# A change to a kernel

A Trainium2 kernel in Tile. Each change is traced through the code before it is run; then its result is given, and at the end why.

## The inputs

From the reference program:

~~~python
D_MODEL = 1024
BATCH = 1
SEQ = 512
DEPTH = 2
GRID_W = 64
CTX_LEN = 256
HEAD_DIM = 64
N_Q_HEADS = 8
N_KV_HEADS = 2
ATTN_WIDTH = N_Q_HEADS * HEAD_DIM
KV_WIDTH = 2 * N_KV_HEADS * HEAD_DIM
CONV_CH = D_MODEL - ATTN_WIDTH
CONF_K = 31
ROPE_AXIS_DIM = HEAD_DIM // 2
ROPE_THETA = 10000.0
Q_BLOCK = 128
EVEN_IN = ATTN_WIDTH + KV_WIDTH + 2 * CONV_CH
SC_K = 3
N_EXPERTS = 16
EC_CAPACITY = 2
EXPERT_FF = 1024
N_MOD = 6
EPS = 1e-6
N_EVEN = (DEPTH + 1) // 2
N_ODD = DEPTH // 2
kernel_name = "hybrid_attn_conformer_shortconv_ec_moe_dit"
_drawn_inputs = setup_inputs
def setup_inputs(seed: int = 0) -> dict:
    key = jax.random.key(seed)
    ks = iter(jax.random.split(key, 32))
    def nrm(shape, s):
        return jax.random.normal(next(ks), shape, jnp.float32) * s
    def gain(shape):
        return 1.0 + nrm(shape, 0.1)
    L, D, E, F = DEPTH, D_MODEL, N_EXPERTS, EXPERT_FF
    return {
        "x": nrm((BATCH, SEQ, D), 1.0),
        "c": nrm((BATCH, D), 1.0),
        "ctx": nrm((BATCH, CTX_LEN, D), 1.0),
        "c_ctx": nrm((D,), 1.0),
        "ada_w": nrm((L, D, N_MOD * D), 0.5 * D ** -0.5),
        "ada_b": nrm((L, N_MOD * D), 0.1),
        "norm1_g": gain((L, D)),
        "norm2_g": gain((L, D)),
        "ev_w_in": nrm((N_EVEN, D, EVEN_IN), D ** -0.5),
        "ev_q_g": gain((N_EVEN, HEAD_DIM)),
        "ev_k_g": gain((N_EVEN, HEAD_DIM)),
        "ev_conv_w": nrm((N_EVEN, CONF_K, CONV_CH), CONF_K ** -0.5),
        "ev_conv_b": nrm((N_EVEN, CONV_CH), 0.02),
        "ev_ln_g": gain((N_EVEN, CONV_CH)),
        "ev_ln_b": nrm((N_EVEN, CONV_CH), 0.02),
        "ev_w_out": nrm((N_EVEN, ATTN_WIDTH + CONV_CH, D), (ATTN_WIDTH + CONV_CH) ** -0.5),
        "sc_w_in": nrm((N_ODD, D, 3 * D), D ** -0.5),
        "sc_conv_w": nrm((N_ODD, SC_K, D), SC_K ** -0.5),
        "sc_w_out": nrm((N_ODD, D, D), D ** -0.5),
        "moe_w_r": nrm((L, D, E), D ** -0.5),
        "moe_w_gate": nrm((L, E, D, F), D ** -0.5),
        "moe_w_up": nrm((L, E, D, F), D ** -0.5),
        "moe_w_down": nrm((L, E, F, D), F ** -0.5),
        "final_g": gain((D,)),
    }
def setup_inputs(seed=0):
    import zlib
    import numpy as np
    out = dict(_drawn_inputs(seed))
    spreads = {}
    factors = {'ctx': 5.438,
     'ev_q_g': 8.0,
     'ev_k_g': 8.0,
     'ev_conv_b': 8.0,
     'ev_ln_g': 2.944,
     'ev_ln_b': 8.0}
    for name, (base, spread) in spreads.items():
        noise = np.random.default_rng([zlib.crc32(name.encode()), seed]).standard_normal(out[name].shape)
        drawn = base * np.exp(spread * noise) if base else spread * noise
        out[name] = jnp.asarray(drawn.astype(out[name].dtype))
    for name, factor in factors.items():
        out[name] = (out[name] * factor).astype(out[name].dtype)
    return out
~~~

## The kernel

This version passes the check below. Parts that the changes do not touch are left out, as marked.

~~~python
from contextlib import ExitStack
import concourse.bass as bass
import concourse.tile as tile
from concourse import mybir
from concourse.masks import make_identity
from concourse._compat import with_exitstack
F32 = mybir.dt.float32
BF16 = mybir.dt.bfloat16
F32R = mybir.dt.float32r
I32 = mybir.dt.int32
U32 = mybir.dt.uint32
AF = mybir.ActivationFunctionType
OP = mybir.AluOpType
AX = mybir.AxisListType
D = 1024
S = 512
KD = D // 128
NT = S // 128
NCTX = 2
NE = 16
EPS = 1e-6
TAPS = 31
GATE = (1, 3, 9, 13)
SCHED = {"order": (
# ... lines 25 to 45 left out
def backbone(ctx, tc, x, c, cx, c_ctx, ada_w, ada_b, norm1_g, norm2_g, ev_w_in, ev_q_g, ev_k_g,
# ... lines 47 to 51 left out
    keep = ctx.enter_context(tc.tile_pool(name="keep", bufs=1))
    ringp = ctx.enter_context(tc.tile_pool(name="ringp", bufs=5))
    bigp = ctx.enter_context(tc.tile_pool(name="bigp", bufs=9))
    wp = ctx.enter_context(tc.tile_pool(name="wp", bufs=3))
    tp = ctx.enter_context(tc.tile_pool(name="tp", bufs=11))
    pp = ctx.enter_context(tc.tile_pool(name="pp", bufs=5))
    sp = ctx.enter_context(tc.tile_pool(name="sp", bufs=4))
    psum = ctx.enter_context(tc.tile_pool(name="psum", bufs=1, space=bass.MemoryType.PSUM))
    dramp = ctx.enter_context(tc.tile_pool(name="dramp", bufs=1, space=bass.MemoryType.DRAM))
    cnt = [0]
    def nm(p):
        cnt[0] += 1
        return f"{p}{cnt[0]}"
    def T(shape, dt=F32):
        return tp.tile(shape, dt, tag="t", name=nm("t"))
    def BIG(shape, dt=F32):
        return bigp.tile(shape, dt, tag="big", name=nm("big"))
    def W(shape, dt=F32):
        return wp.tile(shape, dt, tag="w", name=nm("w"))
    def P3(shape, dt=F32):
        return pp.tile(shape, dt, tag="p", name=nm("p"))
    def C4(shape, dt=F32):
        return tp.tile(shape, dt, tag="t", name=nm("t"))
    def RING(shape):
        return ringp.tile(shape, F32, tag="ring", name=nm("ring"))
    slots = [0]
    def SLOT(shape):
        i = slots[0]
        slots[0] += 1
        j = (i if i < 2 else i - 2 if i < 18 else i - 3) % 16
        return BIG(shape) if i == 18 or j >= 8 else RING(shape) if j < 5 else W(shape)
    def PA(shape):
        return psum.tile(shape, F32, tag="pa", name=nm("pa"), bufs=2)
    def PB(shape):
        return psum.tile(shape, F32, tag="pb", name=nm("pb"), bufs=4)
    def SM(shape, dt=F32, tag="sm", bufs=14):
        return sp.tile(shape, dt, tag=tag, name=nm("sm"), bufs=bufs)
    def K(shape, name, dt=F32):
        return keep.tile(shape, dt, tag=name, name=name)
    def bcast_rows(src, n):
        return bass.AP(tensor=src.tensor, offset=src.offset, ap=[[0, 128], [1, n]])
    early = RING([128, 2048])
    used = [0]
    def EARLY(*dims):
        n = 1
        for d in dims:
            n *= d
        a = early[:, used[0]:used[0] + n]
        used[0] += n
        if len(dims) == 1:
            return a
        names = "abc"[:len(dims)]
        return a.rearrange(f"p ({' '.join(names)}) -> p {' '.join(names)}", **dict(zip(names, dims)))
    hall = K([128, NT, D], "hall")
    h = [hall[:, t] for t in range(NT)]
    for t in range(NT):
        nc.sync.dma_start(h[t], x[0, t * 128:(t + 1) * 128, :])
    va = T([128, 128])
    act.dma_start(va[0:96], ada_b.rearrange("l (j p) -> (l j) p", p=128))
    act.dma_start(va[96:112], norm1_g.rearrange("l (j p) -> (l j) p", p=128))
    act.dma_start(va[112:128], norm2_g.rearrange("l (j p) -> (l j) p", p=128))
    vb = T([128, 128])
    act.dma_start(vb[36:44], c.rearrange("l (j p) -> (l j) p", p=128))
    act.dma_start(vb[44:52], c_ctx.rearrange("(j p) -> j p", p=128))
    act.dma_start(vb[0:4], ev_conv_b.rearrange("l (j p) -> (l j) p", p=128))
    act.dma_start(vb[4:8], ev_ln_g.rearrange("l (j p) -> (l j) p", p=128))
    act.dma_start(vb[8:12], ev_ln_b.rearrange("l (j p) -> (l j) p", p=128))
    act.dma_start(vb[12:36], sc_conv_w.rearrange("l k (j p) -> (l k j) p", p=128))
    vc = T([128, 128])
    act.dma_start(vc[0:124], ev_conv_w.rearrange("l k (j p) -> (l k j) p", p=128))
    qkg = EARLY(128)
    pool.dma_start(qkg[:, 0:64], bcast_rows(ev_q_g, 64))
    pool.dma_start(qkg[:, 64:128], bcast_rows(ev_k_g, 64))
    cst = EARLY(2, NT, 32)
    pool.dma_start(cst[:, 0], rope_cos.rearrange("(t p) f -> p t f", p=128))
    pool.dma_start(cst[:, 1], rope_sin.rearrange("(t p) f -> p t f", p=128))
    wr = K([128, 2, KD, NE], "wr")
    for l in range(2):
        pool.dma_start(wr[:, l], moe_w_r[l].rearrange("(k p) e -> p k e", p=128))
    wra = K([128, KD, 32], "wra")
    pool.memset(wra, 0.0)
    ident = K([128, 128], "ident")
    make_identity(nc, ident)
    ones = K([128, 128], "ones")
    dve.memset(ones, 1.0)
    sel = K([128, 2], "sel")
    dve.memset(sel, 0.0)
    for j in range(4):
        dve.memset(sel[32 * j:32 * j + 1, 0:1], 1.0)
    G5 = K([128, D], "G5")
    iota = K([128, 128], "iota")
    pool.iota(iota, pattern=[[1, 128]], base=0, channel_multiplier=0, allow_small_or_imprecise_dtypes=True)
    rid = K([128, NT, 2], "rid")
    pool.iota(rid[:, :, 1], pattern=[[128, NT]], base=0, channel_multiplier=1, allow_small_or_imprecise_dtypes=True)
    pidx = K([128, 1], "pidx")
    pool.iota(pidx, pattern=[[0, 1]], base=0, channel_multiplier=1, allow_small_or_imprecise_dtypes=True)
    tri = K([128, 128], "tri", BF16)
    dve.tensor_scalar(tri, iota, pidx, None, op0=OP.is_ge)
    ones16 = K([128, 128], "ones16", BF16)
    dve.memset(ones16, 1.0)
    def vec_T(src, n, dst):
        p = PB([128, 128])
        pe.transpose(p[:, 0:n], src[0:n, :], ident[0:n, 0:n])
        dve.tensor_copy(dst, p[:, 0:n])
        return dst
    vbT = vec_T(vb, 52, K([128, 52], "vbT"))
    vaT = vec_T(va, 128, K([128, 128], "vaT"))
    vcT = vec_T(vc, 124, EARLY(124))
    csil = EARLY(KD, 32)
    dve.memset(csil, 0.0)
    cs0 = K([128, KD], "cs0")
    act.activation(cs0, vbT[:, 36:44], AF.Silu)
    act.activation(csil[:, :, 0], vbT[:, 36:44], AF.Silu)
    act.activation(csil[:, :, 1], vbT[:, 44:52], AF.Silu)
    mT = [[K([128, 48], f"mT{l}{b}") for b in range(2)] for l in range(2)]
    def ada_finish(l, r, ps):
        st = T([128, 4, 128])
        act.copy(st, ps.rearrange("p (a b) -> p a b", b=128))
        pt = PB([128, 4, 4, 32])
        for cb in range(4):
            pe.transpose(pt[:, cb], st[:, cb, :], ident)
        for b in range(2 if l == 0 and r == 0 else 1):
            dve.tensor_tensor(
                mT[l][b][:, r * 16:(r + 1) * 16].rearrange("p (g a) -> p a g", a=4),
                pt[:, :, :, b],
                vaT[:, l * 48 + r * 16:l * 48 + (r + 1) * 16].rearrange("p (g a) -> p a g", a=4),
                op=OP.add)
    def ada_chunk(l, r, k):
        w = RING([128, 2048])
        nc.sync.dma_start(w, ada_w[l, k * 128:(k + 1) * 128, r * 2048:(r + 1) * 2048])
        return w
# ... lines 183 to 200 left out
    def ada_steps(jobs, ahead):
        ws = {}
        ps = None
        for i, (l, r, k) in enumerate(jobs):
            for n in range(i, min(i + ahead + 1, len(jobs))):
                if n not in ws:
                    ws[n] = ada_chunk(*jobs[n])
            w = ws.pop(i)
            if k == 0:
                ps = PB([128, 512])
            for g in range(4):
                pe.matmul(ps[32 * g:32 * g + 32, :], csil[:, k, :], w[:, g * 512:(g + 1) * 512],
                          start=(k == 0), stop=(k == KD - 1), tile_position=(0, 32 * g))
            if k == KD - 1:
                ada_finish(l, r, ps)
            yield
    def mod_scale(l, b, g0, s0, name):
        a = K([128, KD], name)
        dve.scalar_tensor_tensor(a, mT[l][b][:, s0 * 8:s0 * 8 + 8], 1.0, vaT[:, g0:g0 + 8],
                                 op0=OP.add, op1=OP.mult)
        return a
    def diag4(col):
        dg = T([128, 4, 128])
        dve.tensor_tensor(dg, ident[:, None, :].to_broadcast([128, 4, 128]),
                          col[:, :, None].to_broadcast([128, 4, 128]), op=OP.mult)
        return dg
    def diag_rows(dg):
        p = PB([128, 512])
        pe.matmul(p, ones, dg.rearrange("p a b -> p (a b)"), start=True, stop=True)
        return p
    def row_bcast(col, dst):
        for half in range(2):
            act.copy(dst[half], diag_rows(diag4(col[:, half * 4:half * 4 + 4])))
    def gate_steps(l, G2):
        dg = [diag4(mT[l][0][:, 16 + half * 4:20 + half * 4]) for half in range(2)]
        yield
        for half in range(2):
            G2.append(C4([128, 512]))
            act.copy(G2[half], diag_rows(dg[half]))
        yield
    def by_pairs(a):
        q = min(128, a.shape[1] // 2)
        return a.rearrange("p (g q b) -> p g b q", b=2, q=q)
    def router_steps(l, got):
        a2 = mod_scale(l, 0, 112 + l * 8, 4, f"a2_{l}")
        sh2 = mT[l][0][:, 24:32]
        for k in range(KD):
            pool.tensor_scalar(wra[:, k, 0:NE], wr[:, l, k], a2[:, k:k + 1], None, op0=OP.mult)
# ... lines 249 to 253 left out
        pc = PB([128, NE])
        pe.matmul(pc, ones, ws, start=True, stop=True)
        cb = SM([128, NE])
        dve.tensor_copy(cb, pc)
        pq = PB([128, 2, 2, KD // 2])
        for i, v in enumerate((a2, sh2)):
            for kb in range(2):
                for half in range(2):
                    pe.matmul(pq[64 * half:64 * half + 64, i, kb], by_pairs(ident)[:, 0, kb, :],
                              v.rearrange("p (g b) -> p b g", b=2)[:, half], start=True, stop=True,
                              tile_position=(0, 64 * half))
        av = K([128, 2, KD // 2, 2], "av")
        dve.tensor_copy(av.rearrange("p i g b -> p i b g"), pq)
        got += [av[:, 0].rearrange("p g b -> p (g b)"), av[:, 1].rearrange("p g b -> p (g b)"), cb]
        yield
    def newton_steps(v, ss, inv, n, got):
        dve.tensor_scalar(v, ss, inv, EPS, op0=OP.mult, op1=OP.add)
        ii = SM([128, n], I32, tag=f"nt{n}", bufs=4)
        dve.tensor_scalar(ii, v.bitcast(I32), 1, None, op0=OP.logical_shift_right)
        yield
        y = SM([128, n], tag=f"nt{n}", bufs=4)
        dve.tensor_scalar(y.bitcast(I32), ii, -1.0, float(0x5F3759DF), op0=OP.mult, op1=OP.add)
        dve.tensor_scalar(v, v, -0.5, None, op0=OP.mult)
        t = SM([128, n], tag=f"nt{n}", bufs=4)
        for _ in range(3):
            dve.tensor_tensor(t, y, y, op=OP.mult)
            dve.tensor_tensor(t, t, v, op=OP.mult)
            yield
            dve.scalar_tensor_tensor(y, t, 1.5, y, op0=OP.add, op1=OP.mult)
        got.append(y)
    def newton(v, ss, inv, n):
        got = []
        for _ in newton_steps(v, ss, inv, n, got):
            pass
        return got[0]
    def sum_squares(tiles):
        ss = SM([128, len(tiles)])
        for i, a in enumerate(tiles):
            junk = PA([128, D])
            act.activation(junk, a, AF.Square, accum_out=ss[:, i:i + 1])
        return ss
    def rstd_steps(ss, n, got):
        yield from newton_steps(SM([128, n], tag=f"nt{n}", bufs=4), ss, 1.0 / D, n, got)
    def halves_rstd_steps(ss, tiles, got):
        n = len(tiles)
        s2 = SM([128, n])
        ts_ = slice(tiles[0], tiles[0] + n)
        dve.tensor_tensor(s2, ss[:, 0, ts_], ss[:, 1, ts_], op=OP.add)
        yield from rstd_steps(s2, n, got)
    def diag_of(rstd, dg):
        n = rstd.shape[1]
        dve.tensor_tensor(dg[:, 0:n], ident[:, None, :].to_broadcast([128, n, 128]),
                          rstd[:, :, None].to_broadcast([128, n, 128]), op=OP.mult)
    def rstd_diag(tiles, dg):
        n = len(tiles)
        diag_of(newton(SM([128, n], tag=f"nt{n}", bufs=4), sum_squares(tiles), 1.0 / D, n), dg)
        return dg
    def split(hi, lo, src):
        act.copy(hi, src)
        pool.tensor_tensor(lo, src, hi.bitcast(F32), op=OP.subtract)
    def flip(xr, dg, n, k, p, t0=0):
        for t in range(t0, n):
            pe.matmul(p[:, t * 128:(t + 1) * 128], xr[t][:, k * 128:(k + 1) * 128], dg[:, t], start=True, stop=True)
        return p
    def modulate(src, a, sh, hi, lo, hook=None, ks=range(KD), lag=2):
        for k in ks:
            p = src(k)
            f = T([128, p.shape[1]])
            act.activation(f, p, AF.Identity, scale=a[:, k:k + 1], bias=sh[:, k:k + 1])
            dve.tensor_copy(hi(k), f)
            (pool if k % 2 else dve).tensor_tensor(lo(k), f, hi(k).bitcast(F32), op=OP.subtract)
            if hook and k >= lag:
                hook(k - lag)
        if hook:
            for k in range(KD - lag, KD):
                hook(k)
    def mm3(o, terms, first=True, last=True):
        n = len(terms)
        for i, (ah, al, bh, bl) in enumerate(terms):
            pe.matmul(o, ah, bh, start=first and i == 0, stop=False)
            pe.matmul(o, ah, bl, start=False, stop=False)
            pe.matmul(o, al, bh, start=False, stop=last and i == n - 1)
    def load_piece(src, c0, slot=None):
        w = (slot or RING)([128, KD, 256])
        nc.sync.dma_start(w, src[:, c0:c0 + 256].rearrange("(k p) n -> p k n", p=128))
        return w
    def split_cols(w, j):
        hl = W([128, 2, KD, 128], F32R)
        split(hl[:, 0], hl[:, 1], w[:, :, j * 128:(j + 1) * 128])
        return hl[:, 0], hl[:, 1]
    def split_rows(w, kh):
        hl = W([128, 2, 4, 256], F32R)
        split(hl[:, 0], hl[:, 1], w[:, kh * 4:(kh + 1) * 4, :])
        return hl[:, 0], hl[:, 1]
    def run_units(units, ahead=2, done=None):
        done = done or {}
        for i in range(min(ahead, len(units))):
            if i not in done:
                done[i] = units[i][0]()
        for i, (_, run) in enumerate(units):
            if i + ahead < len(units):
                done[i + ahead] = units[i + ahead][0]()
            run(done.pop(i))
    def chan_mm(p, w, Hh, Hl, mid=None):
        for kh in range(2):
            mm3(p, [(w[0][:, k], w[1][:, k], Hh[k], Hl[k]) for k in range(kh * 4, kh * 4 + 4)],
                first=(kh == 0), last=(kh == 1))
            if kh == 0 and mid:
                mid()
    def tok_mm(p, w, kh, Zh, Zl, n, first, last):
        for k in range(4):
            for t in range(n):
                ts_ = slice(t * 128, (t + 1) * 128)
                z = kh * 4 + k
                mm3(p[:, t], [(Zh[z][:, ts_], Zl[z][:, ts_], w[0][:, k], w[1][:, k])],
                    first=(first and k == 0 and t % 2 == 0), last=(last and k == 3 and t % 2 == 1))
    dg0 = rstd_diag(h, T([128, NT, 128]))
    xT = [BIG([128, 4, S]) for _ in range(2)]
    for i, _ in enumerate(ada_steps([(0, 0, k) for k in range(KD)], 0)):
        for k in {3: (0, 1), 4: (2, 3), 5: (4, 5), 6: (6, 7)}.get(i, ()):
            (act.copy if k % 2 else dve.tensor_copy)(xT[k // 4][:, k % 4], flip(h, dg0, NT, k, PB([128, S])))
    adas = ada_steps([(0, r, k) for r in (1, 2) for k in range(KD)] + [(1, 0, k) for k in range(KD)], 2)
    def fill(n):
        for _ in range(n):
            next(adas, None)
    a1 = mod_scale(0, 0, 96, 1, "a1_0")
    ac = mod_scale(0, 1, 96, 1, "ac_0")
    win = ev_w_in[0]
    pu0 = load_piece(win, 768, BIG)
    pg0 = load_piece(win, 1280, BIG)
    hc = BIG([128, 2, D])
    nc.sync.dma_start(hc, cx[0].rearrange("(t p) d -> p t d", p=128))
    hch = [hc[:, t] for t in range(NCTX)]
    hnh = [BIG([128, 4, S], F32R) for _ in range(2)]
    hnl = [BIG([128, 4, S], F32R) for _ in range(2)]
    Hh = [hnh[k // 4][:, k % 4] for k in range(KD)]
    Hl = [hnl[k // 4][:, k % 4] for k in range(KD)]
    raws = {"u0": pu0, "g0": pg0}
    first = {}
    def first_mm(p, w):
        def f(k):
            mm3(p, [(w[0][:, k], w[1][:, k], Hh[k], Hl[k])], first=(k == 0), last=(k == KD - 1))
        return f
    first[0] = split_cols(raws["u0"], 0)
    first_p = PB([128, S])
    modulate(lambda k: xT[k // 4][:, k % 4], a1, mT[0][0][:, 0:8], lambda k: Hh[k], lambda k: Hl[k], first_mm(first_p, first[0]))
    gpads = [None] * 4
    accs = [None] * 4
    pair = {}
    MID = TAPS // 2
    rest = [k for k in range(TAPS) if k not in (MID, MID - 1)]
    def tap(j, i):
        gp = gpads[j]
        if i == 0:
            pair[j] = [T([128, S]), T([128, S])]
            accs[j] = pair[j][0]
            dve.tensor_scalar(pair[j][0], gp, vcT[:, MID * 4 + j:MID * 4 + j + 1], vbT[:, j:j + 1], op0=OP.mult,
                              op1=OP.add)
            dve.memset(pair[j][1][:, 0:1], 0.0)
            dve.tensor_scalar(pair[j][1][:, 1:S], gp[:, 0:S - 1], vcT[:, MID * 4 - 4 + j:MID * 4 - 3 + j], None,
                              op0=OP.mult)
        elif i < TAPS - 1:
            k = rest[i - 1]
            a, b = max(0, MID - k), min(S, S + MID - k)
            acc = pair[j][i % 2][:, a:b]
            dve.scalar_tensor_tensor(acc, gp[:, a + k - MID:b + k - MID], vcT[:, k * 4 + j:k * 4 + j + 1], acc,
                                     op0=OP.mult, op1=OP.add)
        else:
            dve.tensor_tensor(pair[j][0], pair[j][0], pair[j][1], op=OP.add)
    ev = {}
    def E(name, after, fn):
        ev[name] = (after, fn)
    for j in range(4):
        for i in range(0, TAPS, 2):
            E(f"tp{j}.{i // 2}", [f"tp{j}.{i // 2 - 1}" if i else f"u{GATE[j]}"],
              lambda j=j, i=i: [tap(j, n_) for n_ in range(i, min(i + 2, TAPS))])
    for i in range(24):
        E(f"fl{i}", [f"fl{i - 1}"] if i else [], lambda: fill(1))
    qt = BIG([128, NT, 512])
    kvt = BIG([128, NT + NCTX, 256])
    ck = {}
    def load(name, c0):
        raws[name] = load_piece(win, c0)
    for i, (n_, c0) in enumerate((("kv", 512), ("q0", 0), ("u1", 1024), ("g1", 1536), ("q1", 256))):
        E(f"L{n_}", [], lambda n_=n_, c0=c0: load(n_, c0))
    def glu_units(j):
        def run_u(w):
            if j == 0:
                ck["u"] = first_p
                return
            ck["u"] = PB([128, S])
            chan_mm(ck["u"], w, Hh, Hl)
        def run_g(w):
            psg = PB([128, S])
            chan_mm(psg, w, Hh, Hl)
            sg = T([128, S])
            act.activation(sg, psg, AF.Sigmoid)
            gpads[j] = T([128, S])
            dve.tensor_tensor(gpads[j], ck["u"], sg, op=OP.mult)
        return [(lambda: split_cols(raws[f"u{j // 2}"], j % 2), run_u),
                (lambda: split_cols(raws[f"g{j // 2}"], j % 2), run_g)]
    def ctx_prep():
        ck["d"] = rstd_diag(hch, BIG([128, NCTX, 128]))
        ck["h"] = BIG([128, KD, 256], F32R)
        ck["l"] = BIG([128, KD, 256], F32R)
    def ctx_flip(k):
        modulate(lambda k: flip(hch, ck["d"], NCTX, k, PB([128, 256])), ac, mT[0][1][:, 0:8], lambda k: ck["h"][:, k], lambda k: ck["l"][:, k], ks=[k])
    E("cx", [], ctx_prep)
    for k in range(KD):
        E(f"cf{k}", ["cx"], lambda k=k: ctx_flip(k))
    def kv_unit(kh):
        def run(w):
            if kh == 0:
                ck["p"] = PA([128, NT, 256])
                ck["c"] = PA([128, NCTX, 256])
            tok_mm(ck["p"], w, kh, Hh, Hl, NT, kh == 0, kh == 1)
            tok_mm(ck["c"], w, kh, [ck["h"][:, k] for k in range(KD)], [ck["l"][:, k] for k in range(KD)], NCTX,
                   kh == 0, kh == 1)
            if kh == 1:
                act.copy(kvt[:, 0:NT], ck["p"])
                act.copy(kvt[:, NT:NT + NCTX], ck["c"])
        return (lambda: split_rows(raws["kv"], kh), run)
    def q_unit(i, kh):
        def run(w):
            if kh == 0:
                ck["p"] = PA([128, NT, 256])
            tok_mm(ck["p"], w, kh, Hh, Hl, NT, kh == 0, kh == 1)
            if kh == 1:
                act.copy(qt[:, :, i * 256:(i + 1) * 256], ck["p"])
        return (lambda: split_rows(raws[f"q{i}"], kh), run)
    rs = {}
    def head_rstd(tag, srcs, nhead):
        n = len(srcs) * nhead
        ss = SM([128, n], tag=f"ss{tag}", bufs=1)
        for t, a in enumerate(srcs):
            sq = T([128, nhead, 64])
            act.activation(sq, a.rearrange("p (a b) -> p a b", b=64), AF.Square)
            dve.tensor_reduce(ss[:, t * nhead:(t + 1) * nhead], sq, axis=AX.X, op=OP.add)
        vv = SM([128, n], tag=f"nt{tag}", bufs=1)
        rs[tag] = SM([128, n], tag=f"rs{tag}", bufs=1)
        dve.tensor_copy(rs[tag], newton(vv, ss, 1.0 / 64, n))
    def k_stats():
        head_rstd("k", [kvt[:, t, 0:128] for t in range(NT + NCTX)], 2)
    def q_stats(half):
        head_rstd(f"q{half}", [qt[:, t, half * 256:(half + 1) * 256] for t in range(NT)], 4)
    tabs = []
    def rope_tables():
        for i in range(2):
            tb = G5[:, i * 512:(i + 1) * 512].rearrange("p (a b c) -> p a b c", a=4, b=NT)
            g1 = qkg[:, i * 64:i * 64 + 32]
            g2 = qkg[:, i * 64 + 32:i * 64 + 64]
            for n_, (cs, g) in enumerate(((0, g1), (1, g2), (0, g2), (1, g1))):
                pool.tensor_tensor(tb[:, n_], cst[:, cs], g[:, None, :].to_broadcast([128, NT, 32]), op=OP.mult)
            tabs.append(tb)
    def rope(x1, x2, tb, u, d1, d2):
        pool.tensor_tensor(u[0], x1, tb[0], op=OP.mult)
        pool.tensor_tensor(u[1], x2, tb[1], op=OP.mult)
        pool.tensor_tensor(u[2], x2, tb[2], op=OP.mult)
        pool.tensor_tensor(u[3], x1, tb[3], op=OP.mult)
        pool.tensor_tensor(d1, u[0], u[1], op=OP.subtract)
        pool.tensor_tensor(d2, u[2], u[3], op=OP.add)
    kab = [BIG([128, 2048], F32R) for _ in range(2)]
    KA, KB = [b[:, 0:1536].rearrange("p (a b) -> p a b", a=2) for b in kab]
    KZ = [kab[1][:, 1536:2048], kab[0][:, 1536:1792]]
    def next_head():
        for z, ks_ in zip(KZ, (slice(0, S), slice(S, NK * 128))):
            dve.tensor_copy(z[0:64], KB[0:64, 1, ks_].bitcast(F32))
    dve.tensor_copy(KB[64:128], ones[64:128, 0:1][:, :, None].to_broadcast([64, 2, (NT + NCTX) * 128]))
    QT = [BIG([128, 4, S], F32R) for _ in range(2)]
    NK = NT + NCTX
    kk = {}
    def k_prep():
        kn = kk["n"] = P3([128, NK, 2, 64])
        dve.tensor_tensor(kn, kvt[:, :, 0:128].rearrange("p t (a b) -> p t a b", b=64),
                          rs["k"].rearrange("p (t a) -> p t a", a=2)[:, :, :, None].to_broadcast([128, NK, 2, 64]),
                          op=OP.mult)
        kr = kk["r"] = P3([128, NK, 2, 64])
        dve.tensor_tensor(kr[:, NT:].rearrange("p t a b -> p (t a) b"), kn[:, NT:].rearrange("p t a b -> p (t a) b"),
                          qkg[:, 64:128][:, None, :].to_broadcast([128, 2 * NCTX, 64]), op=OP.mult)
    def no_rows():
        for z in KZ:
            dve.tensor_scalar(z[64:128], ones[64:128, 0:1].to_broadcast([64, z.shape[1]]), 0.0, None, op0=OP.mult)
    def k_rope(a):
        kn, kr = kk["n"], kk["r"]
        u = T([128, 4, NT, 32])
        rope(kn[:, 0:NT, a, 0:32], kn[:, 0:NT, a, 32:64], [tabs[1][:, i] for i in range(4)],
             [u[:, i] for i in range(4)], kr[:, 0:NT, a, 0:32], kr[:, 0:NT, a, 32:64])
    def k_halves(t):
        k2 = kk[t] = T([128, 2, 3, 64], F32R)
        src = kk["r"][:, t]
        act.copy(k2[:, :, 0:2], src[:, :, None, :].to_broadcast([128, 2, 2, 64]))
        dve.tensor_tensor(k2[:, :, 2], src, k2[:, :, 0].bitcast(F32), op=OP.subtract)
    def k_flip(t):
        k2 = kk[t]
        p = PB([128, 2, 2, 128])
        for kv in range(2):
            pe.transpose(p[:, kv, 0], k2[:, kv, 0:2].bitcast(F32).rearrange("p a b -> p (a b)"), ident)
            pe.transpose(p[0:64, kv, 1], k2[:, kv, 2].bitcast(F32), ident)
        act.copy(KA[:, :, t * 128:(t + 1) * 128], p[:, :, 0])
        act.copy(KB[0:64, :, t * 128:(t + 1) * 128], p[0:64, :, 1])
        act.copy(KZ[t // NT][0:64, t % NT * 128:t % NT * 128 + 128], p[0:64, 0, 1])
# ... lines 555 to 564 left out
    def q_prep(half, t):
        hs = slice(half * 4, half * 4 + 4)
        q_ = P3([128, 2, 4, 64])
        qn, qr = q_[:, 0], q_[:, 1]
        qq[half, t] = qr
        dve.tensor_tensor(qn, qt[:, t].rearrange("p (a b) -> p a b", b=64)[:, hs],
                          rs[f"q{half}"][:, t * 4:t * 4 + 4][:, :, None].to_broadcast([128, 4, 64]), op=OP.mult)
        u = T([128, 4, 4, 32])
        rope(qn[:, :, 0:32], qn[:, :, 32:64], [tabs[0][:, i, t][:, None, :].to_broadcast([128, 4, 32]) for i in range(4)],
             [u[:, i] for i in range(4)], qr[:, :, 0:32], qr[:, :, 32:64])
    def q_halves(half, t):
        q2 = T([128, 4, 2, 64], F32R)
        act.copy(q2[:, :, 0], qq[half, t])
        dve.tensor_tensor(q2[:, :, 1], qq[half, t], q2[:, :, 0].bitcast(F32), op=OP.subtract)
        qq[half, t] = q2
    def q_flip(half, t):
        q2 = qq[half, t]
        p = PB([128, 4, 128])
        for i in range(4):
            pe.transpose(p[:, i], q2[:, i].bitcast(F32).rearrange("p a b -> p (a b)"), ident)
        act.copy(QT[half][:, :, t * 128:(t + 1) * 128], p)
# ... lines 586 to 593 left out
    src = ("u0", "g0", "u0", "g0", "kv", "kv", "q0", "q0", "u1", "g1", "q1", "q1", "u1", "g1")
    ws = dict(first)
    def split_unit(i):
        ws[i] = units[i][0]()
# ... lines 598 to 604 left out
        def fold(srcs):
            p = PB([128, S])
            for j in range(4):
                pe.matmul(p[32 * j:32 * j + 32], ones[:, 0:32], srcs[j], start=True, stop=True,
                          tile_position=(0, 32 * j))
            sm_ = T([128, S])
            act.copy(sm_, p)
            return sm_
# ... lines 613 to 633 left out
        py = diag_rows(diag4(rstd))
# ... lines 635 to 641 left out
    NLN = 12
    for i in range(NLN):
        E(f"ln{i}", [f"ln{i - 1}"] if i else [f"tp{j}.15" for j in range(4)], lambda: next(ln))
    def ln_tail(j):
        act.activation(accs[j], accs[j], AF.Silu, scale=vbT[:, 4 + j:5 + j], bias=vbT[:, 8 + j:9 + j])
        dve.tensor_copy(gh[:, j], accs[j])
        dve.tensor_tensor(gl[:, j], accs[j], gh[:, j].bitcast(F32), op=OP.subtract)
    NP = 4
# ... lines 650 to 662 left out
        def mm2(o, ks_):
            pe.matmul(o, QT[g][:, hh % 4, ts_], KA[:, g, ks_], start=True, stop=False)
            pe.matmul(o, QT[g][:, hh % 4, ts_], KZ[ks_.start // S], start=False, stop=True)
# ... lines 666 to 676 left out
    def reduce(pr, n_, t):
        if pr not in mx:
            mx[pr] = SM([128, 2, 2, NT], bufs=2, tag="mx")
            if pr == 0:
                dve.memset(mx[pr], -3.0e38)
        dve.tensor_reduce(mx[pr][:, n_, 0, t:t + 1], sb.pop((pr, n_, t)), axis=AX.X, op=OP.max)
        if pr and t % 2:
            dve.tensor_reduce(mx[pr][:, n_, 1, t - 1:t + 1], sb.pop(2 * pr + n_), axis=AX.X, op=OP.max)
    def max_neg(pr):
        m_ = mm[pr % 2]
        v = mx[pr]
        dve.tensor_tensor(v[:, :, 0], v[:, :, 0], v[:, :, 1], op=OP.max)
        hi = m_[:, :, 0:4].rearrange("p t (n w) -> p n w t", w=2)
        dve.tensor_scalar(hi[:, :, 0].bitcast(F32R), v[:, :, 0], -1.0, None, op0=OP.mult)
        dve.scalar_tensor_tensor(hi[:, :, 1].bitcast(F32R), v[:, :, 0], -1.0, hi[:, :, 0], op0=OP.mult,
                                 op1=OP.subtract)
    def max_rows(pr):
        m_ = mm[pr % 2]
        p = PB([128, S])
        for t in range(NT):
            pe.matmul(p[64:128, t * 128:(t + 1) * 128], m_[:, t], ident, start=True, stop=True, tile_position=(0, 64))
        for n_ in range(2):
            hh = 2 * pr + n_
            qb[hh] = T([128, S], F32R)
            act.copy(qb[hh][0:64], QT[hh // 4][0:64, hh % 4].bitcast(F32))
            act.activation(qb[hh][64:128], p[64:128], AF.Copy, scale=msk[64:128, n_:n_ + 1])
    def score_T(pr, kt):
        g = pr // 2
        ks_ = slice(kt * 128, (kt + 1) * 128)
        p = pts[pr, kt] = PA([128, 2, S])
        for n_ in range(2):
            hh = 2 * pr + n_
            pe.matmul(p[:, n_], KA[:, g, ks_], QT[g][:, hh % 4], start=True, stop=False)
            pe.matmul(p[:, n_], KB[:, g, ks_], qb[hh], start=False, stop=True)
    def expo(pr, kt):
        p = pts[pr, kt]
        pts[pr, kt] = P3([128, 2, S])
        act.activation(pts[pr, kt], p, AF.Exp, scale=0.125)
    def apply_v(pr, kt):
        g = pr // 2
        if kt == 0:
            pos[pr] = PB([128, S])
        pt = pts[pr, kt]
        for n_ in range(2):
            pe.matmul(pos[pr][64 * n_:64 * n_ + 64], kvt[:, kt, 128 + g * 64:192 + g * 64], pt[:, n_],
                      start=(kt == 0), stop=(kt == NK - 1), tile_position=(0, 64 * n_))
        if kt == NK - 1:
            po = pos[pr]
            pos[pr] = T([128, S])
            act.copy(pos[pr], po)
    def key_sum(pr, kt):
        if kt == 1:
            acc[pr] = P3([128, 2, S])
        eng = dve if (pr, kt) == (NP - 1, NK - 1) else pool
        eng.tensor_tensor(acc[pr], pts[pr, 0] if kt == 1 else acc[pr], pts[pr, kt], op=OP.add)
    rws = {}
    def attn_sums(pr):
        sums = PB([128, NT, 2])
        for t in range(NT):
            for n_ in range(2):
                pe.matmul(sums[:, t, n_:n_ + 1], acc[pr][:, n_, t * 128:(t + 1) * 128], ones[:, 0:1], start=True,
                          stop=True)
        rinv = SM([128, NT, 2], tag="rinv", bufs=2)
        dve.reciprocal(rinv, sums)
        rws[pr] = T([128, NT, 2, 64])
        act.copy(rws[pr], rinv[:, :, :, None].to_broadcast([128, NT, 2, 64]))
    def attn_out(pr):
        rr = PB([128, S])
        for t in range(NT):
            pe.matmul(rr[:, t * 128:(t + 1) * 128], rws[pr][:, t].rearrange("p a b -> p (a b)"), ident, start=True,
                      stop=True)
        o = T([128, S])
        dve.tensor_tensor(o, pos[pr], rr, op=OP.mult)
        act.copy(mh[:, pr], o)
        dve.tensor_tensor(ml[:, pr], o, mh[:, pr].bitcast(F32), op=OP.subtract)
    wout = {}
    def out_load(i):
        wout[i] = load_piece(ev_w_out[0], i * 256)
    def out_split(i):
        wout.setdefault("s", {})[i] = split_rows(wout[i], 1)
# ... lines 757 to 801 left out
            def prep():
                if i not in ow:
                    ow[i] = load_piece(wout, i * 256)
                return split_rows(ow[i], halves[second])
# ... lines 806 to 823 left out
        hT = {}
        def logits_flip(i):
            for k in (2 * i, 2 * i + 1):
                p = PB([128, S])
                for t in range(NT):
                    pe.transpose(p[:, t * 128:(t + 1) * 128], h[t][:, k * 128:(k + 1) * 128], ident)
                hT[k] = T([128, S])
                (act.copy if k % 2 else dve.tensor_copy)(hT[k], p)
        def logits_mm(i):
            if i == 0:
                ps["l"] = PB([128, 128])
            pl = ps["l"]
            for k in (2 * i, 2 * i + 1):
                for t in range(NT):
                    pe.matmul(pl[32 * t:32 * t + 32, :], wra[:, k], hT[k][:, t * 128:(t + 1) * 128],
                              start=(k == 0), stop=(k == KD - 1), tile_position=(0, 32 * t))
        after = {(1, 1): [(logits_flip, 0)], (2, 0): [(logits_mm, 0), (logits_flip, 1)], (3, 0): [(logits_mm, 1)],
                 (3, 1): [(logits_flip, 2)]}
# ... lines 842 to 851 left out
    def moe(l, setup, route):
        a2, sh2, cb = setup
        ssp, pl = route
        hd = dramp.tile([S, D], F32, tag=f"hd{l}", name=f"hd{l}")
# ... lines 856 to 861 left out
        ss = SM([128, NT])
# ... lines 863 to 927 left out
        slot = SM([128, NT, NE], tag="sel", bufs=2)
# ... lines 929 to 943 left out
        def scale_rows(pair):
            xg, inv = rows[pair]
            act.activation(xg, xg, AF.Copy, scale=inv)
        def turn(pair):
            pa = [PA([128, 4, 128]) for _ in range(2)]
            xs = [C4([128, 4, 128]) for _ in range(2)]
            xg, _ = rows.pop(pair)
            for k in range(KD):
                pe.transpose(pa[k // 4][:, k % 4], by_pairs(xg)[:, k // 2, k % 2], ident)
            for k in range(KD):
                dve.tensor_scalar(xs[k // 4][:, k % 4], pa[k // 4][:, k % 4], a2[:, k:k + 1], sh2[:, k:k + 1],
                                  op0=OP.mult, op1=OP.add)
            return xs
# ... lines 957 to 968 left out
        def spread(pair, m_):
# ... lines 970 to 972 left out
            C = T([128, S], F32R)
# ... lines 974 to 981 left out
        def split_out(y, gate, yh, yl, dhs):
            for dh in dhs:
                act.activation(yh[:, dh], y[:, dh], AF.Copy, scale=gate)
                dve.scalar_tensor_tensor(yl[:, dh], y[:, dh], gate, yh[:, dh].bitcast(F32), op0=OP.mult,
                                         op1=OP.subtract)
        def gather(Pm):
            pa = [PA([128, 4, 128]) for _ in range(2)]
            xs = [C4([128, 4, 128]) for _ in range(2)]
            def part(ks):
                for k in ks:
                    for t in range(NT):
                        pe.matmul(pa[k // 4][:, k % 4], by_pairs(h[t])[:, k // 2, k % 2], Pm[:, t],
                                  start=(t == 0), stop=(t == NT - 1))
                for k in ks:
                    dve.tensor_scalar(xs[k // 4][:, k % 4], pa[k // 4][:, k % 4], a2[:, k:k + 1], sh2[:, k:k + 1],
                                      op0=OP.mult, op1=OP.add)
            return xs, part
        def scatter(C, yh, yl, tiles=range(NT), dhs=range(2), beside=iter(())):
            for t in tiles:
                for dh in dhs:
                    ds = slice(dh * 512, (dh + 1) * 512)
                    p = PB([128, 512])
                    for y in (yh, yl):
                        pe.matmul(p, C[:, t * 128:(t + 1) * 128], y[:, dh], start=(y is yh), stop=(y is yl))
                    dve.tensor_tensor(h[t][:, ds], h[t][:, ds], p, op=OP.add)
                    next(beside, None)
        def chunks(src, e):
            for kk in range(0, KD, 2):
                if slots[0] in (2, 3):
# ... lines 1011 to 1022 left out
        def halves(ps, lhs, w, k):
            for f in range(2):
                pe.matmul(ps[64 * f:64 * f + 64, :], lhs, w[:, f * 512:(f + 1) * 512], start=(k == 0),
                          stop=(k == KD - 1), tile_position=(0, 64 * f))
        slots[0] = 0
# ... lines 1028 to 1030 left out
        for pair in range(NE // 2):
            for par in range(2):
# ... lines 1033 to 1068 left out
                for k, w in chunks(moe_w_down, e):
                    if par == 0 and prev is not None:
                        scatter(*prev, (k // 2,), (k % 2,))
                    halves(po, hT[:, k % 4, (k // 4) * 64:(k // 4) * 64 + 64], w, k)
                    if k == 5 and par == 1:
                        xs = turn(pair + 1)
                for dh in range(2):
                    hs = slice(64 * dh, 64 * dh + 64)
                    ds = slice(dh * 512, (dh + 1) * 512)
                    dve.tensor_tensor(y[ps_, dh], po[hs], G5[hs, ds], op=OP.mult)
            prev = (C, *(P3([128, 2, 512], F32R) for _ in range(2)))
            if pair + 1 < NE // 2:
                split_out(y, gate, *prev[1:], range(2))
        ss = SM([128, 2, NT])
        def down_half(dh):
            po = PB([128, 512])
            for kk in (0, 4):
                w = SLOT([128, 4, 512])
                for g in range(2):
                    r0 = (kk + 2 * g) * 128
                    nc.sync.dma_start(w[:, 2 * g:2 * g + 2], moe_w_down[l, e, r0:r0 + 256, dh * 512:(dh + 1) * 512]
                                      .rearrange("(p k) n -> p k n", k=2))
                for k in range(4):
                    pe.matmul(po[ps_], hT[:, k, (kk // 4) * 64:(kk // 4) * 64 + 64], w[:, k], start=(kk + k == 0),
                              stop=(kk + k == KD - 1), tile_position=(0, 64))
            dve.tensor_tensor(y[ps_, dh], po[ps_], G5[ps_, dh * 512:(dh + 1) * 512], op=OP.mult)
            split_out(y, gate, *prev[1:], (dh,))
        def squares(dh, t):
            act.activation(PA([128, 512]), h[t][:, dh * 512:(dh + 1) * 512], AF.Square, accum_out=ss[:, dh, t:t + 1])
        def second_half(tiles, beside=iter(())):
            for t in tiles:
                scatter(*prev, (t,), (1,), beside)
                squares(1, t)
            return ss
        down_half(0)
        scatter(*prev, range(2), (0,))
# ... lines 1105 to 1111 left out
    for i in range(3):
        praw[i] = load_piece(sc_w_in[0], (D, 2 * D, 0)[i], BIG)
    a1 = mod_scale(1, 0, 104, 1, "a1_1")
    first = {0: split_cols(praw[0], 0)}
    dg1 = T([128, NT, 128])
    ss = last((0, 1))
    def diag_steps(tiles):
        got = []
        yield from halves_rstd_steps(ss, tiles, got)
        diag_of(got[0], dg1[:, tiles[0]:])
    steps = diag_steps((0, 1))
    last((2, 3), steps)
    for _ in steps:
        pass
    for _ in diag_steps((2, 3)):
# ... lines 1127 to 1129 left out
    Hh = [hnh[k // 4][:, k % 4] for k in range(KD)]
    Hl = [hnl[k // 4][:, k % 4] for k in range(KD)]
    first_p = PA([128, S])
    xT = {}
    def x_flipped(k):
        if k % 4 == 0:
            for j in range(k, k + 4):
                xT[j] = flip(h, dg1, 2, j, PB([128, S]))
            for j in range(k, k + 4):
                flip(h, dg1, NT, j, xT[j], 2)
        return xT[k]
# ... lines 1141 to 1147 left out
        def __init__(self, buf):
            self.buf = buf
        def __getitem__(self, k):
            return self.buf[k // 4][:, k % 4]
    zh, zl = Z(zhb), Z(zlb)
    def sc_unit(j, i):
        def prep():
            if j % 2 == 0 and j:
                praw[i] = load_piece(sc_w_in[0], (D, 2 * D, 0)[i] + (j // 2) * 256)
            return split_cols(praw[i], j % 2)
# ... lines 1158 to 1194 left out
    for t in range(NT):
        pool.tensor_tensor(hf[t][:, lo_], h[t][:, lo_], fg[:, lo_], op=OP.mult)
    def finish_steps(ss, tiles):
        got = []
        yield from halves_rstd_steps(ss, tiles, got)
        for i, t in enumerate(tiles):
            rstd = got[0][:, i:i + 1]
            act.activation(hf[t][:, lo_], hf[t][:, lo_], AF.Copy, scale=rstd)
            if t < 2:
                act.activation(hf[t][:, up], hf[t][:, up], AF.Copy, scale=rstd)
            else:
                dve.scalar_tensor_tensor(hf[t][:, up], h[t][:, up], rstd, fg[:, up], op0=OP.mult, op1=OP.mult)
            nc.sync.dma_start(out[0, t * 128:(t + 1) * 128, :], hf[t])
    ss = last((0, 1))
# ... lines 1209 to 1212 left out
    for _ in steps:
        pass
    for _ in finish_steps(ss, (2, 3)):
        pass
_INS = ['x', 'c', 'ctx', 'c_ctx', 'ada_w', 'ada_b', 'norm1_g', 'norm2_g', 'ev_w_in', 'ev_q_g', 'ev_k_g',
        'ev_conv_w', 'ev_conv_b', 'ev_ln_g', 'ev_ln_b', 'ev_w_out', 'sc_w_in', 'sc_conv_w', 'sc_w_out',
        'moe_w_r', 'moe_w_gate', 'moe_w_up', 'moe_w_down', 'final_g', 'rope_cos', 'rope_sin']
_OUTS = [((1, 512, 1024), 'float32')]
def _rope_tables():
    import numpy as _np
    f = _np.float32
    pos = _np.arange(S)
    row, col = (pos // 64).astype(f), (pos % 64).astype(f)
    inv = _np.power(f(10000.0), -_np.arange(0, 32, 2).astype(f) / f(32)).astype(f)
    ang = _np.concatenate([row[:, None] * inv, col[:, None] * inv], axis=-1).astype(f)
    return _np.cos(ang).astype(f), _np.sin(ang).astype(f)
def kernel(**inputs):
# ... lines 1230 to 1238 left out
    for name in _INS:
        a = _np.ascontiguousarray(inputs[name])
        arrays[f"in_{name}_dram"] = a
        args.append(nc.dram_tensor(f"in_{name}_dram", a.shape, _mybir.dt.from_np(a.dtype), kind="ExternalInput").ap())
    for i, (shape, dtype) in enumerate(_OUTS):
        dt = _mybir.dt.from_np(_np.dtype(dtype))
        args.append(nc.dram_tensor(f"out_{i}_dram", shape, dt, kind="ExternalOutput").ap())
# ... lines 1246 to 1248 left out
    got = tuple(r.results[0][f"out_{i}_dram"] for i in range(len(_OUTS)))
    return got[0]
~~~

## The check

Each version is built for the chip and then run in the instruction-level simulator with its race detector on. The run must end, and the outputs must be finite and agree with the reference within bounds. A version can fail by a data race, a semaphore race, a deadlock, NaN or inf, wrong values, a read of memory that it has not written, or a refusal by the build. The simulator fills memory that was never written with NaN and refuses most reads of bytes that still belong to an earlier tile. Tile gives a tile its slot at its first write; tiles of one tag take their slots in the order in which the code first writes them, while other ready work may be reordered; a deadlock over slots is found when the kernel is built.

## Change 1, to the kernel above

~~~diff
--- before.py
+++ after.py
@@ -106,13 +106,16 @@
     h = [hall[:, t] for t in range(NT)]
     for t in range(NT):
         nc.sync.dma_start(h[t], x[0, t * 128:(t + 1) * 128, :])
+    vd = T([128, 128])
+    act.dma_start(vd[0:8], c.rearrange("l (j p) -> (l j) p", p=128))
+    act.dma_start(vd[8:16], c_ctx.rearrange("(j p) -> j p", p=128))
+    ident = K([128, 128], "ident")
+    make_identity(nc, ident)
     va = T([128, 128])
     act.dma_start(va[0:96], ada_b.rearrange("l (j p) -> (l j) p", p=128))
     act.dma_start(va[96:112], norm1_g.rearrange("l (j p) -> (l j) p", p=128))
     act.dma_start(va[112:128], norm2_g.rearrange("l (j p) -> (l j) p", p=128))
     vb = T([128, 128])
-    act.dma_start(vb[36:44], c.rearrange("l (j p) -> (l j) p", p=128))
-    act.dma_start(vb[44:52], c_ctx.rearrange("(j p) -> j p", p=128))
     act.dma_start(vb[0:4], ev_conv_b.rearrange("l (j p) -> (l j) p", p=128))
     act.dma_start(vb[4:8], ev_ln_g.rearrange("l (j p) -> (l j) p", p=128))
     act.dma_start(vb[8:12], ev_ln_b.rearrange("l (j p) -> (l j) p", p=128))
@@ -130,8 +133,6 @@
         pool.dma_start(wr[:, l], moe_w_r[l].rearrange("(k p) e -> p k e", p=128))
     wra = K([128, KD, 32], "wra")
     pool.memset(wra, 0.0)
-    ident = K([128, 128], "ident")
-    make_identity(nc, ident)
     ones = K([128, 128], "ones")
     dve.memset(ones, 1.0)
     sel = K([128, 2], "sel")
@@ -154,15 +155,20 @@
         pe.transpose(p[:, 0:n], src[0:n, :], ident[0:n, 0:n])
         dve.tensor_copy(dst, p[:, 0:n])
         return dst
-    vbT = vec_T(vb, 52, K([128, 52], "vbT"))
-    vaT = vec_T(va, 128, K([128, 128], "vaT"))
-    vcT = vec_T(vc, 124, EARLY(124))
     csil = EARLY(KD, 32)
     dve.memset(csil, 0.0)
     cs0 = K([128, KD], "cs0")
-    act.activation(cs0, vbT[:, 36:44], AF.Silu)
-    act.activation(csil[:, :, 0], vbT[:, 36:44], AF.Silu)
-    act.activation(csil[:, :, 1], vbT[:, 44:52], AF.Silu)
+    pd = PB([128, 128])
+    pe.transpose(pd[:, 0:16], vd[0:16, :], ident[0:16, 0:16])
+    act.activation(csil[:, :, 0], pd[:, 0:8], AF.Silu)
+    act.activation(csil[:, :, 1], pd[:, 8:16], AF.Silu)
+    act.activation(cs0, pd[:, 0:8], AF.Silu)
+    ss0 = SM([128, NT])
+    for t in range(NT):
+        act.activation(PA([128, D]), h[t], AF.Square, accum_out=ss0[:, t:t + 1])
+    vaT = K([128, 128], "vaT")
+    vbT = K([128, 36], "vbT")
+    vcT = EARLY(124)
     mT = [[K([128, 48], f"mT{l}{b}") for b in range(2)] for l in range(2)]
     def ada_finish(l, r, ps):
         st = T([128, 4, 128])
@@ -266,24 +272,27 @@
         dve.tensor_copy(av.rearrange("p i g b -> p i b g"), pq)
         got += [av[:, 0].rearrange("p g b -> p (g b)"), av[:, 1].rearrange("p g b -> p (g b)"), cb]
         yield
-    def newton_steps(v, ss, inv, n, got):
+    def newton_steps(v, ss, inv, n, got, beside=False):
         dve.tensor_scalar(v, ss, inv, EPS, op0=OP.mult, op1=OP.add)
         ii = SM([128, n], I32, tag=f"nt{n}", bufs=4)
         dve.tensor_scalar(ii, v.bitcast(I32), 1, None, op0=OP.logical_shift_right)
         yield
-        y = SM([128, n], tag=f"nt{n}", bufs=4)
+        if beside:
+            y = PB([128, n])
+        else:
+            y = SM([128, n], tag=f"nt{n}", bufs=4)
+        t = SM([128, n], tag=f"nt{n}", bufs=4)
         dve.tensor_scalar(y.bitcast(I32), ii, -1.0, float(0x5F3759DF), op0=OP.mult, op1=OP.add)
         dve.tensor_scalar(v, v, -0.5, None, op0=OP.mult)
-        t = SM([128, n], tag=f"nt{n}", bufs=4)
         for _ in range(3):
-            dve.tensor_tensor(t, y, y, op=OP.mult)
-            dve.tensor_tensor(t, t, v, op=OP.mult)
+            dve.tensor_tensor(t, y, v, op=OP.mult)
+            dve.tensor_tensor(t, t, y, op=OP.mult)
             yield
             dve.scalar_tensor_tensor(y, t, 1.5, y, op0=OP.add, op1=OP.mult)
         got.append(y)
-    def newton(v, ss, inv, n):
+    def newton(v, ss, inv, n, beside=False):
         got = []
-        for _ in newton_steps(v, ss, inv, n, got):
+        for _ in newton_steps(v, ss, inv, n, got, beside):
             pass
         return got[0]
     def sum_squares(tiles):
@@ -306,7 +315,7 @@
                           rstd[:, :, None].to_broadcast([128, n, 128]), op=OP.mult)
     def rstd_diag(tiles, dg):
         n = len(tiles)
-        diag_of(newton(SM([128, n], tag=f"nt{n}", bufs=4), sum_squares(tiles), 1.0 / D, n), dg)
+        diag_of(newton(SM([128, n], tag=f"nt{n}", bufs=4), sum_squares(tiles), 1.0 / D, n, True), dg)
         return dg
     def split(hi, lo, src):
         act.copy(hi, src)
@@ -315,13 +324,13 @@
         for t in range(t0, n):
             pe.matmul(p[:, t * 128:(t + 1) * 128], xr[t][:, k * 128:(k + 1) * 128], dg[:, t], start=True, stop=True)
         return p
-    def modulate(src, a, sh, hi, lo, hook=None, ks=range(KD), lag=2):
+    def modulate(src, a, sh, hi, lo, hook=None, ks=range(KD), lag=2, F=None):
         for k in ks:
             p = src(k)
-            f = T([128, p.shape[1]])
+            f = (F or T)([128, p.shape[1]])
             act.activation(f, p, AF.Identity, scale=a[:, k:k + 1], bias=sh[:, k:k + 1])
             dve.tensor_copy(hi(k), f)
-            (pool if k % 2 else dve).tensor_tensor(lo(k), f, hi(k).bitcast(F32), op=OP.subtract)
+            (pool if k % 2 and F is None else dve).tensor_tensor(lo(k), f, hi(k).bitcast(F32), op=OP.subtract)
             if hook and k >= lag:
                 hook(k - lag)
         if hook:
@@ -367,9 +376,17 @@
                 z = kh * 4 + k
                 mm3(p[:, t], [(Zh[z][:, ts_], Zl[z][:, ts_], w[0][:, k], w[1][:, k])],
                     first=(first and k == 0 and t % 2 == 0), last=(last and k == 3 and t % 2 == 1))
-    dg0 = rstd_diag(h, T([128, NT, 128]))
+    dg0 = T([128, NT, 128])
+    diag_of(newton(SM([128, NT], tag="nt4", bufs=4), ss0, 1.0 / D, NT), dg0)
     xT = [BIG([128, 4, S]) for _ in range(2)]
     for i, _ in enumerate(ada_steps([(0, 0, k) for k in range(KD)], 0)):
+        if i == 2:
+            vec_T(va, 128, vaT)
+        if i == 5:
+            pu0 = load_piece(ev_w_in[0], 768, BIG)
+        if i == 6:
+            vec_T(vb, 36, vbT)
+            vec_T(vc, 124, vcT)
         for k in {3: (0, 1), 4: (2, 3), 5: (4, 5), 6: (6, 7)}.get(i, ()):
             (act.copy if k % 2 else dve.tensor_copy)(xT[k // 4][:, k % 4], flip(h, dg0, NT, k, PB([128, S])))
     adas = ada_steps([(0, r, k) for r in (1, 2) for k in range(KD)] + [(1, 0, k) for k in range(KD)], 2)
@@ -379,7 +396,6 @@
     a1 = mod_scale(0, 0, 96, 1, "a1_0")
     ac = mod_scale(0, 1, 96, 1, "ac_0")
     win = ev_w_in[0]
-    pu0 = load_piece(win, 768, BIG)
     pg0 = load_piece(win, 1280, BIG)
     hc = BIG([128, 2, D])
     nc.sync.dma_start(hc, cx[0].rearrange("(t p) d -> p t d", p=128))
@@ -396,7 +412,7 @@
         return f
     first[0] = split_cols(raws["u0"], 0)
     first_p = PB([128, S])
-    modulate(lambda k: xT[k // 4][:, k % 4], a1, mT[0][0][:, 0:8], lambda k: Hh[k], lambda k: Hl[k], first_mm(first_p, first[0]))
+    modulate(lambda k: xT[k // 4][:, k % 4], a1, mT[0][0][:, 0:8], lambda k: Hh[k], lambda k: Hl[k], first_mm(first_p, first[0]), F=PB)
     gpads = [None] * 4
     accs = [None] * 4
     pair = {}
@@ -448,7 +464,7 @@
             chan_mm(psg, w, Hh, Hl)
             sg = T([128, S])
             act.activation(sg, psg, AF.Sigmoid)
-            gpads[j] = T([128, S])
+            gpads[j] = ck["u"]
             dve.tensor_tensor(gpads[j], ck["u"], sg, op=OP.mult)
         return [(lambda: split_cols(raws[f"u{j // 2}"], j % 2), run_u),
                 (lambda: split_cols(raws[f"g{j // 2}"], j % 2), run_g)]
@@ -457,7 +473,7 @@
         ck["h"] = BIG([128, KD, 256], F32R)
         ck["l"] = BIG([128, KD, 256], F32R)
     def ctx_flip(k):
-        modulate(lambda k: flip(hch, ck["d"], NCTX, k, PB([128, 256])), ac, mT[0][1][:, 0:8], lambda k: ck["h"][:, k], lambda k: ck["l"][:, k], ks=[k])
+        modulate(lambda k: flip(hch, ck["d"], NCTX, k, PB([128, 256])), ac, mT[0][1][:, 0:8], lambda k: ck["h"][:, k], lambda k: ck["l"][:, k], ks=[k], F=PB)
     E("cx", [], ctx_prep)
     for k in range(KD):
         E(f"cf{k}", ["cx"], lambda k=k: ctx_flip(k))
@@ -491,7 +507,7 @@
             dve.tensor_reduce(ss[:, t * nhead:(t + 1) * nhead], sq, axis=AX.X, op=OP.add)
         vv = SM([128, n], tag=f"nt{tag}", bufs=1)
         rs[tag] = SM([128, n], tag=f"rs{tag}", bufs=1)
-        dve.tensor_copy(rs[tag], newton(vv, ss, 1.0 / 64, n))
+        dve.tensor_copy(rs[tag], newton(vv, ss, 1.0 / 64, n, True))
     def k_stats():
         head_rstd("k", [kvt[:, t, 0:128] for t in range(NT + NCTX)], 2)
     def q_stats(half):
@@ -1089,9 +1105,14 @@
                     nc.sync.dma_start(w[:, 2 * g:2 * g + 2], moe_w_down[l, e, r0:r0 + 256, dh * 512:(dh + 1) * 512]
                                       .rearrange("(p k) n -> p k n", k=2))
                 for k in range(4):
-                    pe.matmul(po[ps_], hT[:, k, (kk // 4) * 64:(kk // 4) * 64 + 64], w[:, k], start=(kk + k == 0),
-                              stop=(kk + k == KD - 1), tile_position=(0, 64))
-            dve.tensor_tensor(y[ps_, dh], po[ps_], G5[ps_, dh * 512:(dh + 1) * 512], op=OP.mult)
+                    for q in range(2):
+                        pe.matmul(po[64 * q:64 * q + 64, 0:256], hT[:, k, (kk // 4) * 64:(kk // 4) * 64 + 64],
+                                  w[:, k, q * 256:q * 256 + 256], start=(kk + k == 0), stop=(kk + k == KD - 1),
+                                  tile_position=(0, 64 * q))
+            for q in range(2):
+                qs = slice(64 * q, 64 * q + 64)
+                dve.tensor_tensor(y[ps_, dh, q * 256:q * 256 + 256], po[qs, 0:256],
+                                  G5[qs, dh * 512 + q * 256:dh * 512 + q * 256 + 256], op=OP.mult)
             split_out(y, gate, *prev[1:], (dh,))
         def squares(dh, t):
             act.activation(PA([128, 512]), h[t][:, dh * 512:(dh + 1) * 512], AF.Square, accum_out=ss[:, dh, t:t + 1])
~~~

### Trace

1. The diff, hunk by hunk.
 - Head: new `vd` (tag "t") gets `c` and `c_ctx` in rows 0:16; `ident` is built earlier; `vb` loses rows 36:52.
 - Setup: `csil` takes its EARLY columns before `vcT`; new PB tile `pd`; SiLU reads `pd`; `ss0` is summed at once; `vbT` shrinks to 36 columns; the three `vec_T` calls leave.
 - `newton_steps`: a `beside` flag puts `y` in a PB bank; `t` becomes (y·v)·y.
 - `rstd_diag`: passes True.
 - `modulate`: new `F`; `f` may be a PB tile, and then the low part stays on `dve`.
 - `dg0`: uses `ss0`; `vec_T` and the `pu0` load move into the first ada loop.
 - The first `modulate` and `ctx_flip`: `F=PB`.
 - `gpads[j] = ck["u"]`: the gated activation stays in its PB bank.
 - `head_rstd`: `beside` True.
 - `down_half`: each 512-column product becomes two of 256 columns on two column tiles.

2. Head. Does `vd` have its bytes before use? `vd[0:8]` takes `c` (1024 = 8×128), and `vd[8:16]` takes `c_ctx`. `pe.transpose(pd[:, 0:16], vd[0:16, :], ident[0:16, 0:16])` reads exactly rows 0 to 15. `make_identity` now stands before every reader in the code. `pd[:, 0:8]` is c and `pd[:, 8:16]` is c_ctx, matching old columns 36:44 and 44:52. ScalarE may read PSUM. `dve.memset(csil, 0.0)` precedes both column writes, a tracked write after write on one tile.

3. `vbT` with 36 columns. Rows of `vb` written: 0:4, 4:8, 8:12, 12:36, which are all of 0:36. `vec_T(vb, 36, vbT)` reads only those. Printed readers use `vbT[:, j:j + 1]`, `4 + j` and `8 + j`; the convolution weights occupy 12:36. The old columns 36:52 had their printed readers in the three SiLU lines, all now on `pd`.

4. The printed EARLY columns: qkg 128, cst 256, csil 256, vcT 124 give 764 of 2048, the same sum in another order. The regions do not overlap.

5. Are `vaT`, `vbT` and `vcT` written before their first read in code order? The loop body runs after each yield. At i=2 `vaT` is written. The first reader is `ada_finish` inside the step k=7, which runs before the eighth yield, so five steps later. `mod_scale` follows the loop. At i=6 `vbT` and `vcT` are written; taps come in later events. `pu0` exists from i=5 and `raws = {"u0": pu0, ...}` follows the loop.

6. BIG order and count. First writes are now xT[0] (i=3), pu0 (i=5), xT[1] (i=5, k=4), pg0, hc, four hn tiles: nine tiles for nine slots, as before. `pu0` waits on no later tile. The "t" tag at this point holds vd, va, vb, vc, dg0 and then `st`: six of 11.

7. `dg0`. `newton(SM([128, NT], tag="nt4", bufs=4), ss0, 1.0 / D, NT)` uses the tag that `f"nt{n}"` gives for n=4. v, ii, y, t make four tiles on four slots. Allocating `t` before y's write does not matter, since a slot is given at first write, and y is written first.

8. Newton arithmetic. v is scaled by -0.5, so t = y·v·y = -0.5·v·y², and `y = (t + 1.5)·y` is unchanged apart from rounding. With `y` in PSUM, does any instruction take two PSUM inputs? The Trainium skill's PSUM page says the second would read as zeros. `(t, y, v)`: one. `(t, t, y)`: one. `scalar_tensor_tensor(y, t, 1.5, y)`: one. The old `y*y` would have been two, and it is gone. The integer write `y.bitcast(I32)` is a 4-byte dtype, which the same page permits. `diag_of` reads ident from SBUF and rstd from PSUM; `tensor_copy(rs[tag], ...)` reads one.

9. `modulate` with `F=PB`. GpSimd may not touch PSUM; `(pool if k % 2 and F is None else dve)` gives `dve` for every k when F is set. ACT writes fp32 to `f`. `tensor_tensor(lo(k), f, hi)` has one PSUM input. Other calls keep F None and an SBUF `f`.

10. `gpads[j]` in PSUM. `dve.tensor_tensor(gpads[j], ck["u"], sg)` writes in place, elementwise at the same addresses, 4-byte, after the product's last matmul. Each tap reads `gp` with `acc` in SBUF and column scalars from `vcT`: one PSUM tensor input. The shifted slices stay in range: k=0 gives a=15 and gp[0:497]; k=30 gives b=497 and gp[15:512]. All printed tap instructions are on `dve`. PA takes 2×2 banks and PB four, all eight banks as before.

11. Can the four PB slots deadlock? Long holders now include `ps` of an ada job, and each gp from its product's first matmul to its last tap. After gates 1 and 3, gp0 and gp1 are live; with `ps` that is three. `ctx_flip` needs p and f together, a fourth and a fifth. Is the wait for `f` endless? It needs one release. The taps of gp0 need gp0, `vcT`, `vbT` and two "t" tiles taken at `tap(0, 0)`; none waits on a later PB tile. They can be issued while `f` waits, and their end frees a bank. The `p` of that flip is freed after f is written.

12. The later gates. Gate 9: gp2 with psg, `ps` and perhaps gp1; gate 13: `ps`, gp2, ck["u"], psg make four even if gp2 is not finished. `ada_finish` frees `ps` through `act.copy(st, ps)` before `pt` is taken, so `pt` does not wait on its own source. A cycle would need a tap's first "t" pair queued behind a "t" tile whose release needs the blocked PB tile. The event order in `SCHED` is left out, so this cannot be excluded by count; "t" also loses the four gpads and the `f` tiles of the calls with `F=PB`, so that tag is looser than before.

13. The first `modulate`: f0, f1, f2, then first_p (hook lag 2), then f3 onward. Each f is freed by two `dve` operations, which need nothing of first_p. No wait loops back.

14. `down_half`. q=0 writes po[0:64, 0:256] at tile (0,0), q=1 writes po[64:128, 0:256] at (0,64). Does one `start` clear the other's bits? The skill's PSUM page clears per bank and written quadrant; these are quadrants 0-1 and 2-3, so no. Column tiles sharing a bank on disjoint partitions are allowed by the same page. Trips: kk=0,k=0 starts both; kk=4,k=3 stops both. Weight columns q·256 land in y columns q·256 of half dh: first trip 0:256, last 256:512. In the MoE, G5 is now also read at rows 0:64 of columns 512:768. Its fill for the MoE is in left-out lines; the printed `row_bcast` multiplies by a full 128×128 `ones`, which gives all rows alike. Shifting partitions from 0:64 to `ps_` has the form of `y[ps_, dh], po[hs], G5[hs, ds]` above, with one PSUM input.

15. Weighing. No certain fault was met. The riskiest access is the long hold of gp in a PB bank beside two-bank users such as `ctx_flip`; it closes on the taps needing nothing but `vcT`, `vbT` and two "t" tiles, with the unseen event order as the remaining risk of a slot deadlock. The lesser one is G5's upper rows. The forecast is that the version passes.

Verdict before the run: it passes the check (chance of passing: 75 in 100).

### Result

The version deadlocked.

~~~text
DeadlockException: Deadlock detected!
Tile pb106_592 (needed by I-593, InstActivation from kernel.py::331) is waiting for a slot of tag 'pb' of pool 'psum' (bufs=4); all of that tag's slots are held by pb101_530, pb105_589, pb49_311, pb72_395.
Tile ring112_619 (needed by I-620, InstDMACopy from kernel.py::347) is waiting for a slot of tag 'ring' of pool 'ringp' (bufs=5); all of that tag's slots are held by ring104_583, ring1_83, ring74_403, ring96_495, ring99_521.
If the tiles on a line above must be live at the same time, raise bufs= for their tag or give some of them another tag.
  line 1267, in kernel: with _tile.TileContext(nc) as tc:
~~~

## Trying a fix

The first line concerns the `pb` tag: I-593, the activation in `modulate`, cannot place `pb106_592`, the `f` of a `ctx_flip`. Counting `nm` calls makes `pb49_311` `first_p`, now `gpads[0]`; `pb105_589` is that flip's `p`. The instruction spacing makes `pb72_395` very likely the ada `ps` and `pb101_530` the second gated product, in unit 3. Four tiles fill four slots and `f` is the fifth. `gpads[j] = ck["u"]` set this off by turning a short product into a holder for 31 taps. The second line's `ring112_619`, I-620, is a `load_piece`, likely held up behind this stall. A repair must keep live PB tiles within four in code order without relying on later taps. Returning only `gpads` to "t" does so for all four `j`; moving `f` alone would leave the gated products in PB.

~~~diff
--- before.py
+++ after.py
@@ -465,5 +465,5 @@
             sg = T([128, S])
             act.activation(sg, psg, AF.Sigmoid)
-            gpads[j] = ck["u"]
+            gpads[j] = T([128, S])
             dve.tensor_tensor(gpads[j], ck["u"], sg, op=OP.mult)
         return [(lambda: split_cols(raws[f"u{j // 2}"], j % 2), run_u),
~~~

At `ctx_flip` the worst printed set becomes `ps`, one pending `ck["u"]`, `p` and `f`: four tiles on four slots. Each product is freed once its gate multiplication has read it. The "t" tag regains four long tiles, which the passing kernel already carried together with the `f` tiles now in PB. Remaining risks are the left-out event order and a value fault hidden so far, chiefly the upper columns of G5 at rows 0:64. Passing is likely. Chance of passing: 83 in 100.

The patched version passed the check.

The run confirms that with the one line restored the build orders the kernel and the outputs agree; the patched version was not run on a chip. The patch cures the fault and gives up keeping the gated products in PSUM, while the `F=PB` calls stay. Which tiles held two of the slots, and why the ring load waited, rest partly on left-out lines and were not tested.

## Why change 1 failed

The rule comes from the message: a first write waits until a slot of its tag is free. Before the change `f` and the gated product were "t" tiles, so a flip asked for one PB bank and a product left its bank at the gate's multiplication. Why the remaining taps were not issued first is not shown.

On a chip. The build stops while the instructions are being ordered, so no program exists and nothing reaches a chip.

The trace in hindsight. Step 11 counted rightly that with gp0, gp1 and `ps` live, "`ctx_flip` needs p and f together, a fourth and a fifth", then dismissed it with "They can be issued while `f` waits, and their end frees a bank." That assumed, unchecked, that a long chain of taps would finish past the blocked activation. The chain runs to `tp0.15`, and `E(f"cf{k}", ["cx"], ...)` ties no `cf` event to finished taps. Two banks needed at once, beside held banks on four slots, was the visible warning.

Step 12 counted gate 13 as exactly four banks, with none to spare. It looked for a cycle only through a tap's first "t" pair, yet the message lists no tile of tag "t" as waiting. Step 15 ranked the right access as riskiest but closed it on the claim of step 11. No step followed the ring tag, the message's second line. Step 14 holds, and the patched version leaves `down_half` alone.

To carry over. When a change moves a tile into a tag, or makes a tile hold its slot for longer, add the tiles that one instruction needs at once to those of the tag that may still be held. Do not count on a reader that the code writes after the blocked first write to free the slot, unless it is shown that it can be issued first.
